# A change to a kernel

A Trainium2 kernel in raw Bass. Each change is traced through the code before it is run; then its result is given, and at the end why.

## The inputs

From the reference program:

~~~python
D_MODEL = 1024
BATCH = 1
SEQ = 512
DEPTH = 1
PLE_DIM = 256
HEAD_DIM = 64
D_CONF = 3 * D_MODEL // 8
D_SHORT = 3 * D_MODEL // 8
D_POOL = D_MODEL - D_CONF - D_SHORT
D_IN = 2 * D_CONF + 3 * D_SHORT + D_POOL
IN_SPLITS = tuple(int(v) for v in np.cumsum([D_CONF, D_CONF, D_SHORT, D_SHORT, D_SHORT]))
CONF_KERNEL = 31
SHORT_KERNEL = 3
POOL_WINDOWS = (2, 4, 8, 16)
N_POOL_GROUPS = len(POOL_WINDOWS)
POOL_GROUP = D_POOL // N_POOL_GROUPS
N_EXPERTS = 32
TOP_K = 4
D_EXPERT = D_MODEL
SWIGLU_LIMIT = 7.0
SWIGLU_ALPHA = 1.702
MOE_BLOCK = 128
LN_EPS = 1e-5
DEEPNORM_ALPHA = float((2 * DEPTH) ** 0.25)
DEEPNORM_BETA = float((8 * DEPTH) ** -0.25)
ATTN_WIDTH = D_MODEL // 2
ATTN_HEADS = 8
ATTN_HEAD_DIM = ATTN_WIDTH // ATTN_HEADS
DILATED_PAIRS = ((128, 1), (512, 4), (2048, 16))
ATTN_BLOCK = 128
ROPE_THETA = 10000.0
HGRN_WIDTH = D_MODEL - ATTN_WIDTH
HGRN_EXPAND = 128
HGRN_HEADS = HGRN_WIDTH // HGRN_EXPAND
HGRN_CHUNK = 16
NORM_EPS = 1e-6
def setup_inputs(seed=0):
    out = dict(first_inputs(seed))
    for name, value in second_inputs(seed + 1).items():
        if name != "x":
            out[name + "_2"] = value
    return out
def setup_inputs(seed=0):
    import zlib
    import numpy as np
    out = dict(_drawn_inputs(seed))
    spreads = {}
    factors = {'conv_a_b': 2.698,
     'ln_a_b': 3.908,
     'router_b': 2.71,
     'b_gate_up': 7.932,
     'b_down': 5.238,
     'norm1_w_2': 4.296,
     'hgrn_norm_w_2': 6.846,
     'norm2_w_2': 13.47,
     'final_norm_w_2': 7.444}
    for name, (base, spread) in spreads.items():
        noise = np.random.default_rng([zlib.crc32(name.encode()), seed]).standard_normal(out[name].shape)
        drawn = base * np.exp(spread * noise) if base else spread * noise
        out[name] = __import__('jax').numpy.asarray(drawn.astype(out[name].dtype))
    for name, factor in factors.items():
        out[name] = (out[name] * factor).astype(out[name].dtype)
    return out
~~~

## The kernel

This version passes the check below. Parts that the changes do not touch are left out, as marked.

~~~python
from contextlib import ExitStack
import numpy as np
import concourse.bass as bass
from concourse import mybir
ALU = mybir.AluOpType
ACT = mybir.ActivationFunctionType
AX = mybir.AxisListType
F32 = mybir.dt.float32
F32R = mybir.dt.float32r
I32 = mybir.dt.int32
U32 = mybir.dt.uint32
P = 128
S = 512
D = 1024
KT = D // P
TT = S // P
C_CONF = 384
NC_T = C_CONF // P
D_POOL = 256
CONV_A = 31
CONV_B = 3
POOL_PAD = 16
E = 32
TOPK = 4
ALPHA = float(2 ** 0.25)
LN_EPS = 1e-5
NORM_EPS = 1e-6
LIMIT = 7.0
SW_ALPHA = 1.702
TOP_GATE = float(LIMIT / (1.0 + np.exp(-SW_ALPHA * LIMIT)))
CAP = 96
BLOCKS = (S * TOPK + E * (CAP - 1)) // CAP
TABLE = BLOCKS + 2
LEAST_BLOCKS = -(-S * TOPK // CAP)
MAX_PER_EXPERT = -(-S // CAP)
META = 64
NB_META = 56
META_T = META - 1
META_LAST = META - 2
CHUNKS = 2
GU_PIECES = 8
PIECES = 12
ORDER = [0, 1, 10, 11, 2, 3, 4, 5, 6, 7, 8, 9]
PLACE = [ORDER.index(i) for i in range(PIECES)]
PAIRS = 4
HEADS = 8
DH = 64
SCALE = DH ** -0.5
HG_HEADS = 4
LEVELS = 9
AHEAD = 4
TILE_LEVELS = 7
VT_STEPS = [3 * KT, 3 * KT + 4, 4 * KT] + [4 * KT + (3 * n + 1) // 2 for n in range(1, 22)] + [8 * KT] * 9
VT_ORDER = [(g, k) for g in range(4) for k in range(KT)] \
    + [(g, k) for half in range(2) for g in (4, 5) for k in range(4 * half, 4 * half + 4)] \
    + [(g, k) for g in (6, 7) for k in range(KT)]
VT_DONE = [next(u for u in range(HEADS * TT) if VT_STEPS[u + 1] > VT_ORDER.index((g, KT - 1))) for g in range(3, 8)]
O_AT = [24, 26, 28, 30]
FFN = 2816
FFN_T = FFN // P
NEG = -1.0e30
RING = 6
CH = 4096
HW = CH // 2
PRE = 10
PRE_SLOT = [0, 1, 3, 0, 1, 2, 3, 5, 4, 3]
RING2 = 3
HALVES = 14
LAST_HALF = 4
AT_ROW = [q * S - P * (q * (q - 1) // 2) for q in range(TT + 1)]
AT_HEAD = AT_ROW[TT]
FFN_HALVES = FFN_T + FFN_T // 2
FRAW = 3
FPAIRS = 3
PAR = {}
# ... lines 76 to 82 left out
N_PAR = _at
class Steps:
    def __init__(self, eng, sem, base=0):
        self.eng, self.sem, self.base, self.n = eng, sem, base, 0
    def __call__(self, ins):
        self.mark(ins)
        self.wait()
    def mark(self, ins):
        ins.then_inc(self.sem, 1)
        self.n += 1
    def wait(self):
        self.eng.wait_ge(self.sem, self.base + self.n)
def build(nc, a):
    ctx = ExitStack()
    with ctx:
        def sb(name, shape, dt=F32):
            return ctx.enter_context(nc.sbuf_tensor(name, shape, dt))
        def sem(name):
            return ctx.enter_context(nc.semaphore(name))
        parts = [CH, CH, CH, CH, 2 * CH]
        with ExitStack() as alias:
            ring_r = [alias.enter_context(nc.sbuf_tensor(f"ring_r{n}", [P, w], F32R)) for n, w in enumerate(parts)]
            room_r = alias.enter_context(nc.sbuf_tensor("room_r", [P, 24576], F32R))
# ... lines 106 to 118 left out
        bank = [ctx.enter_context(nc.psum_tensor(f"bank{i}", [P, 512], F32)) for i in range(8)]
        def v(at, n):
            return room[:, at:at + n]
        def vr(at, n):
            return room_r[:, at:at + n]
        def ring_at(at, n, of=None):
            q = min(at // CH, 4)
            return (ring if of is None else of)[q][:, at - q * CH:at - q * CH + n]
        def slot(n):
            return ring_at(n * CH, CH)
        def pcol(name, n=0):
            return par[:, PAR[name] + n:PAR[name] + n + 1]
# ... lines 131 to 133 left out
        before = cst[:, 2 * P:3 * P]
# ... lines 135 to 138 left out
        zw_lo = [None, ring_at(CH, CH, ring_r), ring_at(3 * CH, CH, ring_r), ring_at(0, CH, ring_r), ring_at(CH, KT * P, ring_r)]
        zw_hi = [None, ring_at(2 * CH, CH, ring_r), vr(20480, CH), vr(0, CH), ring_at(CH + KT * P, KT * P, ring_r)]
        z = v(4096, 17 * S).rearrange("p (j t) -> p j t", j=17)
        UP = 544
        upad = v(12800, NC_T * UP).rearrange("p (i t) -> p i t", i=NC_T)
        cpad = v(14432, NC_T * 516).rearrange("p (i t) -> p i t", i=NC_T)
        PP = S + POOL_PAD
        ppad = v(15980, 2 * PP).rearrange("p (i t) -> p i t", i=2)
        invcnt = v(17036, 2 * S).rearrange("p (i t) -> p i t", i=2)
        pwin = v(18060, 2 * PP).rearrange("p (i t) -> p i t", i=2)
        mu_a = v(19116, S)
        rs_a = v(19628, S)
        AV, AG, CG, BV, BG, PL = [0, 2, 4], [1, 3, 5], [6, 8, 10], [7, 9, 11], [14, 15, 16], [12, 13]
        mixT = [z[:, j, :] for j in AV + BG + PL]
        hn = v(20480, TT * D).rearrange("p (i d) -> p i d", i=TT)
        acc = v(16384, TT * D).rearrange("p (i d) -> p i d", i=TT)
        hT = v(0, KT * S).rearrange("p (k t) -> p k t", k=KT)
        pT = v(15360, 2 * S).rearrange("p (k t) -> p k t", k=2)
        sgate = [v(22528 + n * S, S) for n in range(4)]
        pproj = [v(14336, S), v(14848, S), v(8192, S), v(8704, S)]
        bdn = v(11264, D)
        GT = v(9216, S)
        oh = v(9728, TT * TOPK * E).rearrange("p (i k e) -> p i k e", i=TT, k=TOPK)
        ohw = v(10240, TT * TOPK * E).rearrange("p (i k e) -> p i k e", i=TT, k=TOPK)
        mask = v(10752, TT * E).rearrange("p (i e) -> p i e", i=TT)
        gmat = v(10880, TT * E).rearrange("p (i e) -> p i e", i=TT)
        pos = v(11008, TT * E).rearrange("p (i e) -> p i e", i=TT)
        logit = v(11136, TT * E).rearrange("p (i e) -> p i e", i=TT)
        cmp_be = v(4096, NB_META * E)
        plet = v(6656, S)
        lgT = v(5888, S)
        braw = v(20480, 4 * 512)
        bias_tab = vr(12288, 4 * 512)
        sel_cur = vr(7680, CAP)
        sel_all = v(7808, NB_META)
        xg = v(4096, D)
        xT_hi = vr(0, KT * P).rearrange("p (k s) -> p k s", k=KT)
        xT_lo = vr(1024, KT * P).rearrange("p (k s) -> p k s", k=KT)
        up_sb = v(5120, 512)
        sig_sb = v(5632, 512)
        act_sb = [v(6144, 512), v(6656, 512)]
        actT_hi = vr(2048, KT * P).rearrange("p (k s) -> p k s", k=KT)
        actT_lo = vr(3072, KT * P).rearrange("p (k s) -> p k s", k=KT)
        y_sb = v(8192, D)
        raw_w = [ring_at(n * HW, HW) for n in range(PIECES)]
        w_lo = [ring_at(n * HW, HW, ring_r) for n in range(PIECES)]
        w_hi = [vr(at, HW) for at in (20480, 22528, 14336, 9216)]
        idx_tok = sb("idx_tok", [P, 1], U32)
        idx_row = sb("idx_row", [P, 1], U32)
        gate_cur = sb("gate_cur", [P, 1])
        places = sb("places", [P, TABLE, 4], U32)
        mv8 = sb("mv8", [P, TT, 8])
        mi8 = sb("mi8", [P, TT, 8], U32)
        mif = sb("mif", [P, TT, 8])
        gate = sb("gate", [P, TT, TOPK])
        gsum = sb("gsum", [P, TT])
        destf = sb("destf", [P, TT * TOPK])
        dest = sb("dest", [P, TT * TOPK], U32)
        cnt = v(7232, 4 * E).rearrange("p (n e) -> p n e", n=4)
        metaf = v(7168, META)
        stats = sb("stats", [P, 2, 6])
        mva = sb("mva", [P, TT, 2])
        rstd = sb("rstd", [P, 8])
        att_s = sb("att_s", [P, 3 * AHEAD])
        uT_hi = vr(0, KT * S).rearrange("p (k t) -> p k t", k=KT)
        uT_lo = [ring_at(4 * CH + HG_HEADS * AT_HEAD + n * S, S, ring_r) for n in range(6)] \
            + [ring_at(3 * CH + n * S, S, ring_r) for n in (0, 7)]
# ... lines 206 to 216 left out
        AT = ring_at(4 * CH, HG_HEADS * AT_HEAD)
# ... lines 218 to 228 left out
        QB = [0, P, 3 * P, 6 * P]
# ... lines 230 to 232 left out
        un2 = ring_at(4 * CH, CH).rearrange("p (i d) -> p i d", i=TT)
        u2T_hi = vr(0, KT * S).rearrange("p (k t) -> p k t", k=KT)
        u2T_lo = vr(20480, KT * S).rearrange("p (k t) -> p k t", k=KT)
        p_hi = [ring_at(n * CH, HW, ring_r) for n in range(RING2)]
        p_raw = [ring_at(n * CH + HW, HW) for n in range(RING2)]
# ... lines 238 to 246 left out
        h_dram = nc.dram_tensor("h_rows", (S, D), F32).ap()
        sum_dram = nc.dram_tensor("sum_rows", (S + CAP, D), F32).ap()
        slot_dram = nc.dram_tensor("slot_rows", (TABLE * CAP, 4), U32).ap()
        names = """xT_in consts_in xtok_in start_in ln1_rows_in late_in table_zeroed h_out scattered y_out z_ready z_evac
            pads_ready conv_ready sq_ready mean_ready var_ready std_ready ln_a_ready sgl_ready pool_in_ready
            pool_ready short_ready zhi_done zlo_done lgT_ready pool_out_ready mixT_ready mix_ready mix_evac v1_ready s1_ready hn_ready hT_done_a
            hT_done_v hnT_ready h_ready router_ready mask_ready pos_ready e_ready ex_ready meta_ready dest_ready
            gm_ready gT_ready GT_ready pleg_ready plep_ready ple_parts ple_evac bdn_ready bdn_done idx_in sum_begun
            idx_kept tok_kept rows_in bias_in bias_one bias_hi bias_split sel_ready hi_done lo_done used gate_done
            sig_done act_ready xt_ready x_hi x_lo turned act_hi act_lo y_copied ln2_rows_in fin_row_in c2_in s2_ready x2_ready ss_ready
            un_ready unT_ready uT_done_a uT_done_v p_ready p_evac hsig_ready rot_done fK_ready lv_ready lv_upd
# ... lines 258 to 271 left out
        def chunk_cols(n):
            return {4: KT * P, 9: 2 * D}.get(n, CH)
        def chunk(eng, n):
            q = PRE_SLOT[n]
            eng.wait_ge(chunk_in[q], 16 * PRE_SLOT[0:n + 1].count(q))
            return slot(q)
        def after(b, s):
            return b * PIECES + (s + 1)
        def landed(eng, b, s):
            i = ORDER[s]
            eng.wait_ge(raw_in[i], b * 16 if i >= 10 else b * 16 + 16)
        def counted(edge, s):
            return 3 if edge and s in (1, 2) else 1
        def at_cols(h, q, t, n):
            if t == q * P:
                at = (h * TT + q) * P
            else:
                at = HG_HEADS * S + h * (AT_HEAD - S) + AT_ROW[q] - q * P + t - (q + 1) * P
            return AT[:, at:at + n]
        def half_in(eng, h):
            q = h % RING2
            eng.wait_ge(chunk_in[q], 16 * (PRE_SLOT.count(q) + h // RING2 + 1))
        def out_rows(eng, n):
            q = 2 - n
            eng.wait_ge(chunk_in[q], 16 * (PRE_SLOT.count(q) + len(range(q, HALVES, RING2)) + 1))
            return slot(q).rearrange("p (k c) -> p k c", k=KT)
        def xt_bank(b, q):
            return bank[6 + q] if isinstance(b, int) and b == 0 else bank[q]
        def ffn_used(f):
            return 2 * f + 2 if f < FFN_T else 2 * FFN_T + (f - FFN_T) + 1
        block = ctx.enter_context(nc.Block())
        @block.sync
        def _(sp):
# ... lines 305 to 318 left out
            T = sp.value_load(meta[0:1, META_T:META_T + 1], min_val=LEAST_BLOCKS, max_val=BLOCKS)
            last = sp.value_load(meta[0:1, META_LAST:META_LAST + 1], min_val=LEAST_BLOCKS - 1, max_val=BLOCKS - 1)
            def block_loads(b, first):
                expert = sp.value_load(meta[0:1, bass.ts(b, 1)], min_val=0, max_val=E - 1)
                for i in range(PIECES):
                    if not first:
                        sp.wait_ge(s["used"], after(b, PLACE[i]) if i >= 10 else after(b - 1, PLACE[i]))
                    elif i == 6:
                        sp.wait_ge(s["plep_ready"], 2 * TT)
                    elif i == 8:
                        sp.wait_ge(s["pleg_ready"], 2 * TT)
                    sp.dma_start(raw_w[i], a["wmoe"][bass.ts(expert, 1), i].rearrange("o p n -> (o p) n"))\
                      .then_inc(raw_in[i], 16)
            block_loads(0, True)
            sp.wait_ge(s["h_ready"], 2 * TT)
            sp.dma_start(rowvec[:, 0:D], a["rows"][2:3, :].broadcast_to([P, D])).then_inc(s["ln2_rows_in"], 16)
            sp.dma_start(rowvec[:, D:2 * D], a["rows"][3:4, :].broadcast_to([P, D])).then_inc(s["ln2_rows_in"], 16)
            with sp.Fori(1, BLOCKS) as b:
                with sp.If(b < T):
                    block_loads(b, False)
            for n in range(HALVES):
                if n < RING2:
# ... lines 341 to 354 left out
            for f in range(FFN_HALVES):
# ... lines 356 to 363 left out
                if f == 2 * FRAW:
                    sp.wait_ge(s["o2_ready"], 2 * TT)
                    sp.dma_start(rowvec[:, 0:D], a["rows"][4:5, :].broadcast_to([P, D])).then_inc(s["fin_row_in"], 16)
            for i in range(TT):
                sp.wait_ge(s["out_ready"], i + 1)
# ... lines 369 to 371 left out
        def _(pool):
# ... lines 373 to 388 left out
            pool.dma_start(braw, a["bgu"]).then_inc(s["bias_in"], 16)
            pool.wait_ge(s["bias_in"], 16)
            up_bias = braw.rearrange("p (c h n) -> p c h n", c=CHUNKS, h=2)[0:2 * E, :, 1, :]
            pool.tensor_scalar(up_bias, up_bias, 1.0, None, ALU.add).then_inc(s["bias_one"], 1)
            pool.wait_ge(s["table_zeroed"], 16)
            pool.wait_ge(s["dest_ready"], 1)
            for i in range(TT):
                for k in range(TOPK):
                    c = i * TOPK + k
                    pool.indirect_dma_start(slot_dram, bass.IndirectOffsetOnAxis(ap=dest[:, c:c + 1], axis=0),
                                            pairs[:, 4 * c:4 * c + 4], None).then_inc(s["scattered"], 16)
            pool.wait_ge(s["scattered"], 16 * TT * TOPK)
            pool.dma_start(places_row, slot_dram.rearrange("(p n) o -> p (n o)", p=CAP)).then_inc(s["idx_in"], 16)
            pool.wait_ge(s["idx_in"], 16)
            pool.wait_ge(s["h_out"], 16 * TT)
            pool.wait_ge(s["meta_ready"], 3)
            T = pool.value_load(meta[0:1, META_T:META_T + 1], min_val=LEAST_BLOCKS, max_val=BLOCKS)
            def wait_counted(name, value):
                pool.wait_ge(s[name], value)
                pool.sem_inc(s["pool_waited"], 1)
            def gather(b):
                pool.tensor_copy(idx_tok[0:CAP, :], places[0:CAP, bass.ds(b, 1), 1]).then_inc(s["tok_kept"], 1)
                wait_counted("tok_kept", b + 1)
                pool.indirect_dma_start(xg[0:CAP, :], None, h_dram,
                                        bass.IndirectOffsetOnAxis(ap=idx_tok[0:CAP, :], axis=0))\
                    .then_inc(s["rows_in"], 16)
            def select(b):
                pool.tensor_copy(sel_cur, sel_all[:, bass.ds(b, 1)].broadcast_to([P, CAP])).then_inc(s["sel_ready"], 1)
            def keep_rows(b):
                pool.tensor_copy(idx_row[0:CAP, :], places[0:CAP, bass.ds(b, 1), 0]).then_inc(s["idx_kept"], 1)
                pool.tensor_copy(gate_cur[0:CAP, :], places[0:CAP, bass.ds(b, 1), 2].bitcast(F32)).then_inc(s["idx_kept"], 1)
            def rows_out(b):
                wait_counted("y_copied", b * 2 + 2)
                wait_counted("idx_kept", b * 2 + 2)
                pool.indirect_dma_start(sum_dram, bass.IndirectOffsetOnAxis(ap=idx_row[0:CAP, :], axis=0),
                                        y_sb[0:CAP, :], None, bounds_check=S + CAP - 1, compute_op=ALU.add)\
                    .then_inc(s["y_out"], 16)
            def block_pool(b, first):
                wait_counted("rows_in", b * 16 + 16)
                wait_counted("xt_ready", b + 1)
                gather(b + 1)
                if not first:
                    rows_out(b - 1)
                    wait_counted("y_out", b * 16)
                keep_rows(b)
                wait_counted("used", after(b, PLACE[4]))
                select(b + 1)
            gather(0)
            select(0)
            for i in range(TT):
                pool.wait_ge(s["bdn_done"], 2 * i + 2)
                pool.dma_start(sum_dram[i * P:(i + 1) * P, :], acc[:, i, :]).then_inc(s["sum_begun"], 16)
            block_pool(0, True)
            pool.wait_ge(s["sum_begun"], 16 * TT)
            with pool.Fori(1, BLOCKS + 1) as b:
                with pool.If(b <= T):
                    with pool.If(b < T):
                        block_pool(b, False)
                    with pool.If(b == T):
                        rows_out(b - 1)
        @block.scalar
        def _(act):
            act.dma_start(par[:, :], a["par"]).then_inc(s["consts_in"], 16)
            act.dma_start(cst[:, :], a["cst"]).then_inc(s["consts_in"], 16)
            act.dma_start(invcnt, a["invcnt"].rearrange("p (i t) -> p i t", i=2)).then_inc(s["consts_in"], 16)
            act.dma_start(poolw[:, :, :], a["poolw"].rearrange("p (i t) -> p i t", i=2)).then_inc(s["consts_in"], 16)
            act.dma_start(rw[:, :, :], a["rw"].rearrange("p (k e) -> p k e", k=KT)).then_inc(s["consts_in"], 16)
            act.dma_start(rb[:, :], a["rb"].broadcast_to([P, E])).then_inc(s["consts_in"], 16)
            act.dma_start(eiota[:, :], a["eiota"].broadcast_to([P, E])).then_inc(s["consts_in"], 16)
            act.dma_start(pairs[:, :].bitcast(I32), a["pairs"]).then_inc(s["consts_in"], 16)
            act.dma_start(blockid[:, :], a["blockid"].broadcast_to([P, META])).then_inc(s["consts_in"], 16)
            def z_hi(c):
                chunk(act, c)
                act.activation(zw_hi[c], zw_raw[c], ACT.Copy).then_inc(s["zhi_done"], 1)
            act.wait_ge(s["start_in"], 32)
            act.wait_ge(s["xT_in"], 32)
            act.activation(x_hi[:, 0:KT // 2, :], xT[:, 0:KT // 2, :], ACT.Copy).then_inc(s["zhi_done"], 1)
            act.activation(x_hi[:, KT // 2:KT, :], xT[:, KT // 2:KT, :], ACT.Copy).then_inc(s["zhi_done"], 1)
# ... lines 467 to 476 left out
            for r in range(2):
                act.dma_start(rowvec[:, r * D:(r + 1) * D], a["rows"][r:r + 1, :].broadcast_to([P, D]))\
                   .then_inc(s["ln1_rows_in"], 16)
            for i in range(NC_T):
# ... lines 481 to 504 left out
            act.activation(gate[:, :, :], gate[:, :, :], ACT.Exp).then_inc(s["ex_ready"], 1)
            def split_hi(b, s_, first=False, last=False):
                landed(act, b, s_)
                if not first or s_ >= 8:
# ... lines 509 to 521 left out
            def ple_gate(g):
                act.wait_ge(s["pleg_ready"], g + 1)
                if g >= 4:
                    act.wait_ge(s["ple_evac"], g - 3)
                act.activation(sgate[g % 4], bank[1 + g % 2][:, :], ACT.Sigmoid)
                act.wait_ge(s["plep_ready"], g + 1)
                act.activation(pproj[g % 4], bank[3 + g % 2][:, :], ACT.Copy).then_inc(s["ple_parts"], 1)
            act.wait_ge(s["h_ready"], 2 * TT)
            act.wait_ge(s["hnT_ready"], KT)
            def gathered_hi(b):
                act.wait_ge(s["xt_ready"], b + 1)
                for q in range(2):
                    ins = act.activation(xT_hi[:, 4 * q:4 * q + 4, 0:CAP],
                                         xt_bank(b, q)[:, 0:4 * CAP].rearrange("p (k s) -> p k s", k=4), ACT.Copy)
                ins.then_inc(s["x_hi"], 1)
            for g in range(2 * TT):
                if g == 2 * TT - 1:
                    act.wait_ge(s["pleg_ready"], 2 * TT)
                    gathered_hi(0)
                ple_gate(g)
                if g == 2 * TT - 2:
                    split_hi(0, 0, True)
                if g == 2:
                    act.wait_ge(s["gT_ready"], 1)
                    act.activation(GT[0:E, :], bank[6][0:E, :], ACT.Copy).then_inc(s["GT_ready"], 1)
                if g == 1:
                    act.wait_ge(s["bias_one"], 1)
                    act.activation(bias_tab, braw, ACT.Copy).then_inc(s["bias_hi"], 1)
            act.wait_ge(s["meta_ready"], 3)
            T = act.value_load(meta[0:1, META_T:META_T + 1], min_val=LEAST_BLOCKS, max_val=BLOCKS)
            def sigmoids(b, c):
                act.wait_ge(s["gate_done"], b * CHUNKS + (c + 1))
                act.activation(sig_sb[0:CAP, :], bank[2 * c][0:CAP, :], ACT.Sigmoid, scale=SW_ALPHA)\
                   .then_inc(s["sig_done"], 1)
            def turned_hi(b, c):
                act.wait_ge(s["turned"], b * CHUNKS + (c + 1))
                act.activation(actT_hi[:, 4 * c:4 * c + 4, 0:CAP],
                               bank[4 + c][:, 0:4 * CAP].rearrange("p (k s) -> p k s", k=4), ACT.Copy)\
                   .then_inc(s["act_hi"], 1)
            def outputs(b):
                act.wait_ge(s["used"], after(b + 1, 3))
                act.wait_ge(s["idx_kept"], b * 2 + 2)
                for n in range(2):
                    act.activation(y_sb[0:CAP, n * 512:(n + 1) * 512], bank[6 + n][0:CAP, :], ACT.Copy,
                                   scale=gate_cur[0:CAP, :]).then_inc(s["y_copied"], 1)
            def first_chunk(b, first=False):
                sigmoids(b, 0)
                split_hi(b, 9, first)
                split_hi(b, 10, first)
                turned_hi(b, 0)
                split_hi(b, 11, first)
            split_hi(0, 1, True)
            for s_ in range(4, 9):
                split_hi(0, s_, True)
            first_chunk(0, True)
            with act.Fori(1, BLOCKS + 1) as b:
                with act.If(b <= T):
# ... lines 579 to 596 left out
            def half_hi(h):
                half_in(act, h)
                act.activation(p_hi[h % RING2], p_raw[h % RING2], ACT.Copy).then_inc(s["fhi_done"], 1)
# ... lines 600 to 633 left out
            def vt_out(g):
                act.wait_ge(s["vt_ready"], g + 1)
                if g == 0:
                    act.wait_ge(s["lv_ready"], LEVELS + 1)
                act.activation(v_tok[:, g, :] if g < 4 else i_tok[:, g - 4, :], bank[6 + g % 2][:, :], ACT.Copy)\
                   .then_inc(s["vt_evac"], 1)
            def probs_out(u):
                i = u % TT
                act.wait_ge(s["pt_ready"], u + 1)
                if u >= TT:
                    act.wait_ge(s["pv_ready"], u - TT + 1)
                act.activation(pTa[i], bank[2 + u % 2][:, 0:(i + 1) * P], ACT.Copy).then_inc(s["pt_evac"], 1)
            def head_out(h):
                act.wait_ge(s["pv_ready"], TT * (h + 1))
                lo = (h % 2) * DH
                act.activation(mix_att[lo:lo + DH, h // 2, :], bank[5][lo:lo + DH, :], ACT.Copy)\
                   .then_inc(s["pv_evac"], 1)
            def hgrn_evac(j):
                act.wait_ge(s["o_ready"], j + 1)
                act.activation(on[:, j, :], bank[6][:, :], ACT.Copy)
                for h in range(HG_HEADS):
                    n = j * HG_HEADS + h
                    ins = act.activation(junk[:, h * P:(h + 1) * P], bank[6][:, h * P:(h + 1) * P], ACT.Square, accum_out=hms[:, n:n + 1])
                ins.then_inc(s["o_evac"], 1)
            def exps(u):
                i = u % TT
                act.wait_ge(s["sc_done"], u + 1)
                if u >= AHEAD:
                    act.wait_ge(s["pt_ready"], u - AHEAD + 1)
                act.activation(ex[i], sc[i], ACT.Exp, bias=att_s[:, i:i + 1], scale=-1.0,
                               accum_out=att_s[:, AHEAD + i:AHEAD + i + 1]).then_inc(s["e2_ready"], 1)
# ... lines 665 to 686 left out
            def ffn_hi(f):
                act.wait_ge(chunk_in[3 + f % FRAW], 16 * (PRE_SLOT.count(3 + f % FRAW) + f // FRAW + 1))
                if f >= FPAIRS:
                    act.wait_ge(s["f_ready"], ffn_used(f - FPAIRS))
                elif f >= 1:
                    act.wait_ge(s["o2_ready"], 2 * TT)
                act.activation(f_hi[f % FPAIRS], fraw_w[f % FRAW], ACT.Copy).then_inc(s["fhi_done"], 1)
            def tile_hi(k):
                act.wait_ge(s["f_evac"], k + 1)
                if k >= 4:
                    act.wait_ge(s["f_ready"], ffn_used(FFN_T + (k - 4) // 2))
                act.activation(kt_hi[:, k % 4, :], fact[:, k, :], ACT.Copy).then_inc(s["kt_hi"], 1)
# ... lines 699 to 730 left out
        def _(pe):
            def accumulate(out, pairs):
                n = len(pairs)
                for k, (lhsT, rhs) in enumerate(pairs):
                    ins = pe.matmul(out, lhsT, rhs, start=(k == 0), stop=(k == n - 1))
                return ins
            def product(out, x_hi, x_lo, w_hi, w_lo, start, stop):
                pe.matmul(out, x_hi, w_hi, start=start, stop=False, skip_group_check=True)
                pe.matmul(out, x_hi, w_lo, start=False, stop=False, skip_group_check=True)
                return pe.matmul(out, x_lo, w_hi, start=False, stop=stop, skip_group_check=True)
            pe.wait_ge(s["start_in"], 32)
            w0 = slot(0).rearrange("p (q k c) -> p q k c", q=2, k=KT)
            def first_tile(j, ks):
                for k in ks:
                    ins = pe.matmul(bank[j][:, :], w0[:, j // 2, k, j % 2 * P:(j % 2 + 1) * P], xT[:, k, :], start=(k == 0), stop=(k == KT - 1),
                                    skip_group_check=True)
                return ins
            for j in range(2):
# ... lines 749 to 755 left out
            def z_tile(j):
                c = j // 4
                pe.wait_ge(s["zlo_done"], 2 + c)
                pe.wait_ge(s["z_evac"], j - 3)
                hi, lo = (w[c].rearrange("p (k c) -> p k c", k=KT) for w in (zw_hi, zw_lo))
                at = (j % 4) * P
                for k in range(KT):
                    ins = product(bank[j % 4][:, :], hi[:, k, at:at + P], lo[:, k, at:at + P], x_hi[:, k, :], x_lo[:, k, :],
                                  k == 0, k == KT - 1)
                ins.then_inc(s["z_ready"], 1)
            def mix(g, tiles):
                i, n = divmod(g, 2)
                w = chunk(pe, 5 + n).rearrange("p (k c) -> p k c", k=KT)
                for k in tiles:
                    ins = pe.matmul(bank[g][:, :], mixT[k][:, i * P:(i + 1) * P], w[:, k, :], start=(k == NC_T),
                                    stop=(k == NC_T - 1), skip_group_check=True)
                return ins
            for j in range(4, 17):
# ... lines 774 to 808 left out
            def ple_proj(g):
                i, n = divmod(g, 2)
                w = chunk(pe, 9)[:, 0:2 * D].rearrange("p (k c) -> p k c", k=2)
                if g >= 2:
                    pe.wait_ge(s["ple_parts"], g - 1)
                accumulate(bank[3 + g % 2][:, :],
                           [(pT[:, k, i * P:(i + 1) * P], w[:, k, n * 512:(n + 1) * 512]) for k in range(2)])\
                    .then_inc(s["plep_ready"], 1)
            def ple_gate(g):
                i, n = divmod(g, 2)
                w = chunk(pe, 7 + n).rearrange("p (k c) -> p k c", k=KT)
                accumulate(bank[1 + g % 2][:, :], [(hT[:, k, i * P:(i + 1) * P], w[:, k, :]) for k in range(KT)])\
                    .then_inc(s["pleg_ready"], 1)
            def ple(g):
                ple_proj(g)
                ple_gate(g)
# ... lines 825 to 842 left out
            def gathered(b):
                pe.wait_ge(s["rows_in"], b * 16 + 16)
                for k in range(KT):
                    ins = pe.transpose(xt_bank(b, k // 4)[:, (k % 4) * CAP:(k % 4 + 1) * CAP],
                                       xg[0:CAP, k * P:(k + 1) * P], ident[0:CAP, 0:CAP])
                ins.then_inc(s["xt_ready"], 1)
            def bias_down(g):
                i, n = divmod(g, 2)
                if g >= 2:
                    pe.wait_ge(s["bdn_done"], g - 1)
                else:
                    pe.wait_ge(s["meta_ready"], 1)
                accumulate(bank[5 * (g % 2)][:, :], [(GT[0:E, i * P:(i + 1) * P], bdn[0:E, n * 512:(n + 1) * 512])])\
                    .then_inc(s["bdn_ready"], 1)
            ple(2)
            ple(3)
            pe.wait_ge(s["GT_ready"], 1)
            for g in range(4, 2 * TT):
                ple(g)
                if g == 2 * TT - 2:
                    gathered(0)
                bias_down(2 * g - 8)
                bias_down(2 * g - 7)
            pe.wait_ge(s["meta_ready"], 3)
            T = pe.value_load(meta[0:1, META_T:META_T + 1], min_val=LEAST_BLOCKS, max_val=BLOCKS)
            pe.wait_ge(s["ple_parts"], 2 * TT)
            pe.wait_ge(s["bdn_done"], 2 * TT)
            pe.wait_ge(s["bias_split"], 1)
            def turn(b, c):
                pe.wait_ge(s["act_ready"], b * CHUNKS + (c + 1))
                for r in range(4):
                    ins = pe.transpose(bank[4 + c][:, r * CAP:(r + 1) * CAP],
                                       act_sb[c][0:CAP, r * P:(r + 1) * P], ident[0:CAP, 0:CAP])
                ins.then_inc(s["turned"], 1)
            def biases(c):
                for h in range(2):
                    q = 2 * c + h
                    pe.matmul(bank[q][0:CAP, :], sel_cur, bias_tab[:, q * 512:(q + 1) * 512], start=True, stop=False,
                              skip_group_check=True)
            def gate_up(b, s_, first=False):
                i = ORDER[s_]
                c, at = divmod(i, 4)
                pe.wait_ge(s["lo_done"], after(b, s_))
                hi, lo = (w.rearrange("p (k h n) -> p k h n", k=2, h=2) for w in (w_hi[s_ % PAIRS], w_lo[i]))
                for q in range(2):
                    k = 2 * at + q
                    for h in range(2):
                        ins = product(bank[2 * c + h][0:CAP, :], xT_hi[:, k, 0:CAP], xT_lo[:, k, 0:CAP],
                                      hi[:, q, h, :], lo[:, q, h, :], False, k == KT - 1)
                        if k == KT - 1 and h == 0:
                            ins.then_inc(s["gate_done"], 1)
                ins.then_inc(s["used"], counted(first, s_))
            def down(b, s_, edge=False):
                i = ORDER[s_]
                d = i - GU_PIECES
                pe.wait_ge(s["lo_done"], after(b, s_))
                hi, lo = (w.rearrange("p (r c) -> p r c", r=2) for w in (w_hi[s_ % PAIRS], w_lo[i]))
                for r in range(2):
                    k = 2 * d + r
                    for n in range(2):
                        ins = product(bank[6 + n][0:CAP, :], actT_hi[:, k, 0:CAP], actT_lo[:, k, 0:CAP],
                                      hi[:, r, n * 512:(n + 1) * 512], lo[:, r, n * 512:(n + 1) * 512],
                                      k == 0, k == KT - 1)
                ins.then_inc(s["used"], counted(edge, s_))
            def rest_of_down(b, last=False):
                pe.wait_ge(s["act_lo"], b * CHUNKS)
                down(b, 2, last)
                down(b, 3)
            def block_pe(b, first):
                pe.wait_ge(s["x_lo"], b + 1)
                pe.wait_ge(s["sel_ready"], b + 1)
                biases(0)
                gate_up(b, 0, first)
                gate_up(b, 1, first)
                if not first:
                    rest_of_down(b)
                gate_up(b, 4)
                gate_up(b, 5)
                biases(1)
                gate_up(b, 6)
                gate_up(b, 7)
                turn(b, 0)
                gate_up(b, 8)
                gate_up(b, 9)
                gathered(b + 1)
                if not first:
                    pe.wait_ge(s["y_copied"], b * 2)
                pe.wait_ge(s["act_lo"], b * CHUNKS + 1)
                down(b, 10)
                down(b, 11)
                turn(b, 1)
            block_pe(0, True)
            with pe.Fori(1, BLOCKS + 1) as b:
                with pe.If(b <= T):
                    with pe.If(b < T):
                        block_pe(b, False)
                    with pe.If(b == T):
                        rest_of_down(b, True)
            pe.wait_ge(s["sel_ready"], T + 1)
            pe.wait_ge(s["y_copied"], T * 2)
            for i in range(TT):
# ... lines 944 to 948 left out
            def p_tile(j):
# ... lines 950 to 960 left out
                for k in range(KT):
                    if j == 0:
                        pe.wait_ge(s["uT_done_v"], k + 1)
                    ins = product(bank[j % 2][:, :], hi[:, k, c:c + P], lo[:, k, c:c + P], uT_hi[:, k, :], uT_lo[k],
                                  k == 0, k == KT - 1)
                ins.then_inc(s["p_ready"], 1)
            def level(n):
# ... lines 968 to 972 left out
                for h in range(HG_HEADS):
                    q0 = h * S
                    if n <= TILE_LEVELS:
                        for j in range(TT):
                            at = q0 + j * P
                            ins = pe.matmul(bank[2 + h][:, j * P:(j + 1) * P], hK[:, at:at + P], hQ[:, at:at + P],
                                            start=True, stop=True)
                    elif n == TILE_LEVELS + 1:
                        for j in range(2):
                            at = q0 + 2 * j * P
                            ins = pe.matmul(bank[2 + h][:, j * P:(j + 1) * P], hK[:, at:at + P],
                                            hQ[:, at + P:at + 2 * P], start=True, stop=True)
                    else:
                        for j in range(2):
                            ins = pe.matmul(bank[2 + h][:, 2 * j * P:2 * (j + 1) * P],
                                            hK[:, q0 + j * P:q0 + (j + 1) * P], hQ[:, q0 + 2 * P:q0 + 4 * P],
                                            start=True, stop=True)
                ins.then_inc(s["lv_ready"], 1)
            for j in range(8):
# ... lines 992 to 997 left out
            def vt_step(n):
                g, k = VT_ORDER[n]
                h = 10 + 2 * (g // 4) + k // 4
                pe.wait_ge(s["flo_done"], h + 1)
                hi, lo = (w[h % RING2].rearrange("p (k c) -> p k c", k=4)[:, k % 4, :] for w in (p_hi, p_lo))
                if k == 0 and g >= 2:
                    pe.wait_ge(s["vt_evac"], g - 1)
                i = g % 4
                ins = product(bank[6 + g % 2][:, :], uT_hi[:, k, i * P:(i + 1) * P], uT_lo[k][:, i * P:(i + 1) * P], hi, lo,
                              k == 0, k == KT - 1)
                if k == KT - 1:
                    ins.then_inc(s["vt_ready"], 1)
            def hgrn_out(j):
                pe.wait_ge(s["vt_evac"], 8)
                pe.wait_ge(s["lv_copied"], LEVELS + 1)
                if j >= 1:
                    pe.wait_ge(s["o_evac"], j)
                for h in range(HG_HEADS):
                    for q in range(j + 1):
                        ins = pe.matmul(bank[6][:, h * P:(h + 1) * P], at_cols(h, q, j * P, P),
                                        i_tok[:, q, h * P:(h + 1) * P], start=(q == 0), stop=(q == j), skip_group_check=True)
                ins.then_inc(s["o_ready"], 1)
            def hgrn_turn(j):
                pe.wait_ge(s["on_ready"], j // 2 + 1)
                if j >= 2:
                    pe.wait_ge(s["hmix_ready"], j - 1)
                for h in range(HG_HEADS):
                    ins = pe.transpose(bank[6 + j % 2][:, h * P:(h + 1) * P], on[:, j, h * P:(h + 1) * P], ident)
                ins.then_inc(s["oT_ready"], 1)
            def scores(u):
                h, i = divmod(u, TT)
                lo = (h % 2) * DH
                m = h // 2
                if u >= 2:
                    pe.wait_ge(s["sc_done"], u - 1)
                pe.matmul(bank[u % 2][:, 0:(i + 1) * P], qkT[lo:lo + DH, m, i * P:(i + 1) * P],
                          qkT[lo:lo + DH, 4 + m, 0:(i + 1) * P], start=True, stop=True).then_inc(s["sc_ready"], 1)
            def probs_T(u):
                h, i = divmod(u, TT)
                pe.wait_ge(s["pn_ready"], u + 1)
                if u >= 2:
                    pe.wait_ge(s["pt_evac"], u - 1)
                for j in range(i + 1):
                    ins = pe.transpose(bank[2 + u % 2][:, j * P:(j + 1) * P], ex[i][:, j * P:(j + 1) * P], ident)
                ins.then_inc(s["pt_ready"], 1)
            def values(u):
                h, i = divmod(u, TT)
                lo = (h % 2) * DH
                pe.wait_ge(s["pt_evac"], u + 1)
                if i == 0 and h >= 2:
                    pe.wait_ge(s["pv_evac"], h - 1)
                for j in range(i + 1):
                    ins = pe.matmul(bank[5][lo:lo + DH, i * P:(i + 1) * P], v_tok[:, j, h * DH:(h + 1) * DH],
                                    pTa[i][:, j * P:(j + 1) * P], start=(j == 0), stop=(j == i), skip_group_check=True)
                ins.then_inc(s["pv_ready"], 1)
            def w_out(g, first, last):
                i, n = divmod(g, 2)
                w = out_rows(pe, n)
                for k in range(first, last):
                    ins = pe.matmul(bank[g][:, :], mixed[k][:, i * P:(i + 1) * P], w[:, k, :], start=(k == 0), stop=(k == KT - 1),
                                    skip_group_check=True)
                if last == KT:
                    ins.then_inc(s["o2_ready"], 1)
# ... lines 1061 to 1134 left out
        def _(dve):
            step = Steps(dve, s["dve_steps"])
            def z_lo(c):
                dve.wait_ge(s["zhi_done"], 2 + c)
                dve.tensor_tensor(zw_lo[c], zw_raw[c], zw_hi[c].bitcast(F32), ALU.subtract).then_inc(s["zlo_done"], 1)
# ... lines 1140 to 1145 left out
            def shifted_sum(out, buf, lo, shift, hi=P):
                return dve.tensor_tensor(out[lo:hi], buf[lo:hi, POOL_PAD:PP], buf[lo:hi, POOL_PAD - shift:PP - shift],
                                         ALU.add)
            dve.wait_ge(s["consts_in"], 16 * 9)
            dve.wait_ge(s["pads_ready"], 1)
            def conv(i):
                dve.wait_ge(s["z_evac"], 2 * i + 2)
                step(dve.tensor_tensor(upad[:, i, CONV_A - 1:CONV_A - 1 + S], z[:, AV[i], :], z[:, AG[i], :], ALU.mult))
                o = z[:, AV[i], :]
                for k in range(CONV_A):
                    w = pcol("conv_a_w", i * CONV_A + k)
                    if k == 0:
                        step(dve.tensor_scalar(o, upad[:, i, 0:S], w, None, ALU.mult))
                    else:
                        step(dve.scalar_tensor_tensor(o, upad[:, i, k:k + S], w, o, ALU.mult, ALU.add))
                dve.tensor_scalar(o, o, pcol("conv_a_b", i), None, ALU.add).then_inc(s["conv_ready"], 1)
# ... lines 1162 to 1167 left out
            def short(i):
                dve.wait_ge(s["z_evac"], 8 + 2 * i)
                step(dve.tensor_tensor(cpad[:, i, CONV_B - 1:CONV_B - 1 + S], z[:, CG[i], :], z[:, BV[i], :], ALU.mult))
                o = z[:, CG[i], :]
                for k in range(CONV_B):
                    w = pcol("conv_b_w", i * CONV_B + k)
                    if k == 0:
                        step(dve.tensor_scalar(o, cpad[:, i, 0:S], w, None, ALU.mult))
                    else:
                        step(dve.scalar_tensor_tensor(o, cpad[:, i, k:k + S], w, o, ALU.mult, ALU.add))
# ... lines 1178 to 1207 left out
            def row_stats(i, src, ready):
                for q in range(2):
                    step.mark(dve.bn_stats(stats[:, q, :], src[:, q * 512:(q + 1) * 512]))
                step.wait()
                dve.bn_aggr(mva[:, i, :], stats[:, :, :].rearrange("p a b -> p (a b)")).then_inc(ready, 1)
# ... lines 1213 to 1283 left out
            dve.tensor_tensor(bias_tab[E:2 * E, :], braw[E:2 * E, :], bias_tab[E:2 * E, :].bitcast(F32), ALU.subtract)\
               .then_inc(s["bias_split"], 1)
            def split_lo(b, s_, edge=False):
                i = ORDER[s_]
                dve.wait_ge(s["hi_done"], after(b, s_))
                dve.tensor_tensor(w_lo[i], raw_w[i], w_hi[s_ % PAIRS].bitcast(F32), ALU.subtract)\
                   .then_inc(s["lo_done"], counted(edge, s_))
            dve.wait_ge(s["h_out"], 16 * TT)
            def gathered_lo(b):
                dve.wait_ge(s["x_hi"], b + 1)
                for q in range(2):
                    ins = dve.tensor_tensor(xT_lo[:, 4 * q:4 * q + 4, 0:CAP],
                                            xt_bank(b, q)[:, 0:4 * CAP].rearrange("p (k s) -> p k s", k=4),
                                            xT_hi[:, 4 * q:4 * q + 4, 0:CAP].bitcast(F32), ALU.subtract)
                ins.then_inc(s["x_lo"], 1)
            def gated(g):
                i, n = divmod(g, 2)
                part = acc[:, i, n * 512:(n + 1) * 512]
                dve.wait_ge(s["ple_parts"], g + 1)
                dve.tensor_tensor(plet, sgate[g % 4], pproj[g % 4], ALU.mult).then_inc(s["ple_evac"], 1)
                dve.wait_ge(s["ple_evac"], g + 1)
                dve.wait_ge(s["h_ready"], 2 * i + 2)
                step(dve.scalar_tensor_tensor(part, part, ALPHA, plet, ALU.mult, ALU.add))
            def biased(g):
                part = acc[:, g // 2, g % 2 * 512:(g % 2 + 1) * 512]
                dve.wait_ge(s["bdn_ready"], g + 1)
                dve.tensor_tensor(part, part, bank[5 * (g % 2)][:, :], ALU.add).then_inc(s["bdn_done"], 1)
# ... lines 1311 to 1321 left out
            T = dve.value_load(meta[0:1, META_T:META_T + 1], min_val=LEAST_BLOCKS, max_val=BLOCKS)
            def turned_lo(b, c):
                dve.wait_ge(s["act_hi"], b * CHUNKS + (c + 1))
                dve.tensor_tensor(actT_lo[:, 4 * c:4 * c + 4, 0:CAP],
                                  bank[4 + c][:, 0:4 * CAP].rearrange("p (k s) -> p k s", k=4),
                                  actT_hi[:, 4 * c:4 * c + 4, 0:CAP].bitcast(F32), ALU.subtract)\
                   .then_inc(s["act_lo"], 1)
            def activations(b, c):
                own = Steps(dve, s["moe_dve"], b * (2 * CHUNKS) + 2 * c)
                up, sig = up_sb[0:CAP, :], sig_sb[0:CAP, :]
                dve.wait_ge(s["used"], after(b, 5 + 4 * c))
                own.mark(dve.tensor_scalar(up, bank[2 * c + 1][0:CAP, :], 1.0 - LIMIT, 1.0 + LIMIT, ALU.max, ALU.min))
                dve.wait_ge(s["sig_done"], b * CHUNKS + (c + 1))
                own(dve.tensor_tensor(sig, bank[2 * c][0:CAP, :], sig, ALU.mult))
                dve.scalar_tensor_tensor(act_sb[c][0:CAP, :], sig, TOP_GATE, up, ALU.min, ALU.mult)\
                   .then_inc(s["act_ready"], 1)
            def first_chunk(b, first=False):
                activations(b, 0)
                split_lo(b, 9, first)
                split_lo(b, 10, first)
                turned_lo(b, 0)
                split_lo(b, 11, first)
# ... lines 1344 to 1364 left out
            def combine(i):
                dve.wait_ge(sum_in[i], 16)
                row_stats(i, acc[:, i, :], s["v1_ready"])
            def second_norm(i):
                if i == 0:
                    dve.wait_ge(s["ln2_rows_in"], 32)
                dve.wait_ge(s["v1_ready"], TT + i + 1)
                dve.scalar_tensor_tensor(acc[:, i, :], acc[:, i, :], mva[:, i, 0:1], rowvec[:, 0:D], ALU.subtract, ALU.mult)\
                   .then_inc(s["x2_ready"], 1)
                dve.wait_ge(s["s2_ready"], i + 1)
                step(dve.reciprocal(rstd[:, i:i + 1], rstd[:, i:i + 1]))
                dve.wait_ge(s["x2_ready"], 2 * i + 1)
                dve.scalar_tensor_tensor(h2[:, i, :], acc[:, i, :], rstd[:, i:i + 1], rowvec[:, D:2 * D], ALU.mult, ALU.add)\
                   .then_inc(s["x2_ready"], 1)
            def first_rms(i):
                dve.wait_ge(s["ss_ready"], 2 * i + 2)
                step(dve.reciprocal(rstd[:, 4 + i:5 + i], rstd[:, 4 + i:5 + i]))
                dve.tensor_scalar(un[:, i, :], h2[:, i, :], rstd[:, 4 + i:5 + i], None, ALU.mult).then_inc(s["un_ready"], 1)
            def half_lo(h):
                dve.wait_ge(s["fhi_done"], h + 1)
                dve.tensor_tensor(p_lo[h % RING2], p_raw[h % RING2], p_hi[h % RING2].bitcast(F32), ALU.subtract)\
                   .then_inc(s["flo_done"], 1)
# ... lines 1387 to 1425 left out
            def rotate(m):
                dve.wait_ge(s["p_evac"], m + 1)
                if m == 0:
                    dve.wait_ge(s["c2_in"], 32)
                step.mark(dve.tensor_tensor(qkT[:, m, :], raw[:, m % 2, :], cosT, ALU.mult))
                dve.wait_ge(swap_in[m % 2], 64 * (m // 2 + 1))
                step(dve.tensor_tensor(swp[:, m % 2, :], swp[:, m % 2, :], sinT, ALU.mult))
                dve.tensor_tensor(qkT[:, m, :], qkT[:, m, :], swp[:, m % 2, :], ALU.add).then_inc(s["rot_done"], 1)
            for n in range(LEVELS + 1):
# ... lines 1435 to 1439 left out
                elif n < LEVELS:
                    L = 1 << (n - 1)
# ... lines 1442 to 1444 left out
                    N = HG_HEADS * S // (2 * L)
# ... lines 1446 to 1477 left out
            def masked(u):
                i = u % TT
                w = (i + 1) * P
                dve.wait_ge(s["sc_ready"], u + 1)
                dve.tensor_tensor_reduce(sc[i], bank[u % 2][:, 0:w], madd[:, S - w:S], -SCALE, -NEG * 4,
                                         ALU.add, ALU.min, att_s[:, i:i + 1]).then_inc(s["sc_done"], 1)
            def weighted(u):
                i = u % TT
                total = att_s[:, AHEAD + i:AHEAD + i + 1]
                dve.wait_ge(s["e2_ready"], u + 1)
                step(dve.reciprocal(total, total))
                dve.tensor_scalar(ex[i], ex[i], total, None, ALU.mult).then_inc(s["pn_ready"], 1)
# ... lines 1490 to 1511 left out
            def ffn_lo(f):
                dve.wait_ge(s["fhi_done"], HALVES + f + 1)
                dve.tensor_tensor(f_lo[f % FPAIRS], fraw_w[f % FRAW], f_hi[f % FPAIRS].bitcast(F32), ALU.subtract)\
                   .then_inc(s["flo_done"], 1)
            def tile_lo(k):
                dve.wait_ge(s["kt_hi"], k + 1)
                dve.tensor_tensor(kt_lo[:, k % 4, :], fact[:, k, :], kt_hi[:, k % 4, :].bitcast(F32), ALU.subtract)\
                   .then_inc(s["kt_lo"], 1)
# ... lines 1520 to 1559 left out
def constants():
# ... lines 1561 to 1585 left out
    for n in range(TILE_LEVELS):
        L = 1 << n
# ... lines 1588 to 1590 left out
def kernel(**inputs):
# ... lines 1592 to 1594 left out
    def cols(w, tiles):
        w = w.reshape(w.shape[0] // P, P, -1, P)[:, :, tiles, :]
        return w.transpose(1, 0, 2, 3).reshape(P, -1)
    def per_channel(w):
        n = w.shape[0]
        return w.reshape(n, -1, P).transpose(2, 1, 0).reshape(P, -1)
    def pack(chunks):
        out = np.zeros((len(chunks), P, CH), np.float32)
        for n, c in enumerate(chunks):
            out[n, :, 0:c.shape[1]] = c
        return out
# ... lines 1606 to 1629 left out
    arrays["par"] = np.concatenate(
        [per_channel(x["conv_a_w"][0]), per_channel(x["conv_a_b"]), per_channel(x["ln_a_g"]), per_channel(x["ln_a_b"]),
# ... lines 1632 to 1634 left out
         np.tile(np.array([[LN_EPS, NORM_EPS]], np.float32), (P, 1)), c.pop("expert")], axis=1)
# ... lines 1636 to 1654 left out
    for k, val in arrays.items():
        handles[k[3:]] = nc.dram_tensor(k, val.shape, mybir.dt.from_np(val.dtype), kind="ExternalInput").ap()
    handles["out"] = nc.dram_tensor("out_0", (S, D), F32, kind="ExternalOutput").ap()
# ... lines 1658 to 1661 left out
~~~

## The check

Each version is built for the chip and then run in the instruction-level simulator with its race detector on. The run must end, and the outputs must be finite and agree with the reference within bounds. A version can fail by a data race, a semaphore race, a deadlock, NaN or inf, wrong values, a read of memory that it has not written, or a refusal by the build. The simulator fills memory that was never written with NaN and refuses most reads of bytes that still belong to an earlier tile.

## Change 1, to the kernel above

~~~diff
--- before.py
+++ after.py
@@ -169,7 +169,8 @@
         lgT = v(5888, S)
         braw = v(20480, 4 * 512)
         bias_tab = vr(12288, 4 * 512)
-        sel_cur = vr(7680, CAP)
+        sel_cur = vr(7680, P)
+        spare_cols = vr(0, 4 * KT * P).rearrange("p (k s) -> p k s", k=4 * KT)[:, :, CAP:P]
         sel_all = v(7808, NB_META)
         xg = v(4096, D)
         xT_hi = vr(0, KT * P).rearrange("p (k s) -> p k s", k=KT)
@@ -413,7 +414,7 @@
                                         bass.IndirectOffsetOnAxis(ap=idx_tok[0:CAP, :], axis=0))\
                     .then_inc(s["rows_in"], 16)
             def select(b):
-                pool.tensor_copy(sel_cur, sel_all[:, bass.ds(b, 1)].broadcast_to([P, CAP])).then_inc(s["sel_ready"], 1)
+                pool.tensor_copy(sel_cur, sel_all[:, bass.ds(b, 1)].broadcast_to([P, P])).then_inc(s["sel_ready"], 1)
             def keep_rows(b):
                 pool.tensor_copy(idx_row[0:CAP, :], places[0:CAP, bass.ds(b, 1), 0]).then_inc(s["idx_kept"], 1)
                 pool.tensor_copy(gate_cur[0:CAP, :], places[0:CAP, bass.ds(b, 1), 2].bitcast(F32)).then_inc(s["idx_kept"], 1)
@@ -434,8 +435,11 @@
                 wait_counted("used", after(b, PLACE[4]))
                 select(b + 1)
             gather(0)
-            select(0)
-            for i in range(TT):
+            for i in range(TT):
+                if i == TT - 1:
+                    pool.wait_ge(s["pleg_ready"], 2 * TT)
+                    step(pool.memset(spare_cols, 0.0))
+                    select(0)
                 pool.wait_ge(s["bdn_done"], 2 * i + 2)
                 pool.dma_start(sum_dram[i * P:(i + 1) * P, :], acc[:, i, :]).then_inc(s["sum_begun"], 16)
             block_pool(0, True)
@@ -877,7 +881,7 @@
             def biases(c):
                 for h in range(2):
                     q = 2 * c + h
-                    pe.matmul(bank[q][0:CAP, :], sel_cur, bias_tab[:, q * 512:(q + 1) * 512], start=True, stop=False,
+                    pe.matmul(bank[q][:, :], sel_cur, bias_tab[:, q * 512:(q + 1) * 512], start=True, stop=False,
                               skip_group_check=True)
             def gate_up(b, s_, first=False):
                 i = ORDER[s_]
@@ -887,7 +891,7 @@
                 for q in range(2):
                     k = 2 * at + q
                     for h in range(2):
-                        ins = product(bank[2 * c + h][0:CAP, :], xT_hi[:, k, 0:CAP], xT_lo[:, k, 0:CAP],
+                        ins = product(bank[2 * c + h][:, :], xT_hi[:, k, :], xT_lo[:, k, :],
                                       hi[:, q, h, :], lo[:, q, h, :], False, k == KT - 1)
                         if k == KT - 1 and h == 0:
                             ins.then_inc(s["gate_done"], 1)
@@ -900,7 +904,7 @@
                 for r in range(2):
                     k = 2 * d + r
                     for n in range(2):
-                        ins = product(bank[6 + n][0:CAP, :], actT_hi[:, k, 0:CAP], actT_lo[:, k, 0:CAP],
+                        ins = product(bank[6 + n][:, :], actT_hi[:, k, :], actT_lo[:, k, :],
                                       hi[:, r, n * 512:(n + 1) * 512], lo[:, r, n * 512:(n + 1) * 512],
                                       k == 0, k == KT - 1)
                 ins.then_inc(s["used"], counted(edge, s_))
~~~

### Trace

1. Hunks, in order.
   - Hunk 1: `sel_cur` grows from 96 to 128 words at 7680. `spare_cols` is new: a view of room words 0 to 4096, 32 groups of 128, columns 96 to 127 of each.
   - Hunk 2: `select` fills 128 columns of `sel_cur` and still increments `sel_ready`.
   - Hunk 3: `select(0)` moves into the `sum_dram` loop at i = 3, after a new wait `pleg_ready >= 8` and a new `memset(spare_cols, 0.0)` wrapped in `step`.
   - Hunk 4: `biases` writes all 128 partitions of banks 0 to 3.
   - Hunk 5: `gate_up` takes 128 stationary columns of `xT_hi` and `xT_lo`, again into all of banks 0 to 3.
   - Hunk 6: `down` does the same with `actT_hi` and `actT_lo` into banks 6 and 7.

2. Space of `sel_cur`. It now covers 7680 to 7808, and `sel_all = v(7808, NB_META)` begins exactly at its end. The other printed neighbours are `metaf` 7168 to 7232, `cnt` 7232 to 7360, `plet` 6656 to 7168 and `y_sb` from 8192. None meets words 7776 to 7808. Tile j = 7 of `z` (7680 to 8192) lies below, but it is BV[0], consumed by `short(0)` long before `meta_ready` reaches 3, which the pool awaits. The 96-word version already overlaid that same tile. No overlap with a live printed buffer.

3. Coverage of `spare_cols`. KT * P = 1024, so 4 * 1024 words are 32 groups. Groups 0 to 7 are `xT_hi` (at 0), 8 to 15 `xT_lo` (1024), 16 to 23 `actT_hi` (2048), 24 to 31 `actT_lo` (3072). Each `[:, k, 0:CAP]` writer fills columns 0 to 95, and the memset fills 96 to 127 on all 128 partitions. Every column of the new reads `xT_hi[:, k, :]` and `actT_hi[:, k, :]` therefore has a writer. The names are F32R views of one room and the memset goes through the F32R view too.

4. Does the memset destroy live data? `hT = v(0, KT * S)` occupies exactly words 0 to 4096 and is read by `ple_gate` on the PE. The last such read is g = 7, whose final matmul increments `pleg_ready` to 8. The Trainium skill's TensorE page states that MATMULs start and complete in program order, so every earlier PE read of `hT` is also finished. The pool waits for 8 before the memset. The wait closes it for the printed readers.

5. Does the memset race with ScalarE? At g = 7 `act` also waits `pleg_ready` 8 and then runs `gathered_hi(0)`, so the memset and this write may run together. `act` writes `xT_hi[:, 4*q:4*q+4, 0:CAP]`, words 0 to 95 of each group; the memset touches 96 to 127. DVE's `gathered_lo(0)` writes words 0 to 95 of groups 8 to 15. The byte sets are disjoint, so nothing needs ordering.

6. Does the PE read the zeros only after they land? `step` marks the memset and waits on its increment, and only then comes `select(0)`, whose copy raises `sel_ready` to 1. `block_pe(0)` runs `pe.wait_ge(s["sel_ready"], b + 1)` ahead of `biases(0)`, `gate_up` and `down`. The pool name `step` would be defined among lines 373 to 388, which are left out. The printed `step` on DVE is local to that function. The class `Steps` is usable on any engine; the unseen definition cannot be settled here.

7. Can the moved `select(0)` deadlock? The pool passes `bdn_done` 2, 4, 6 for i = 0 to 2.
   - The PE at g = 4, 5, 6 issues `bias_down` 0 to 5, with nothing there waiting on `sel_ready`.
   - `gathered(0)` at g = 6 needs `rows_in` 16, and `gather(0)` is still before the loop.
   - At g = 7 `ple_proj` needs `ple_parts` 6, supplied by `act` for g = 0 to 5 with no pool dependence in the moved code. Then `pleg_ready` becomes 8 and the pool proceeds.
   - The printed first wait on `sel_ready` is in `block_pe(0)`, after `bdn_done` 8.
   
   The order is acyclic.

8. Reuse of `sel_cur` in later trips. `select(b + 1)` waits `used >= after(b, PLACE[4])`. ORDER.index(4) = 6, so the value is 12b + 7. For b = 0 the increments are 1 (s 0), 3 (s 1), then s 4, 5, 6, making 7. Both `biases(0)` and `biases(1)` come before `gate_up(b, 6)` on the PE, so all reads of the 128 columns are complete. For b = 1, s 2 and s 3 supply their own increments and s 6 reaches 19 = 12 + 7. At the end, `rest_of_down(T - 1, True)` does not read `sel_cur`. `sel_ready` still totals T + 1, as the PE later expects.

9. PSUM partitions 96 to 127. Earlier readers of all 128 partitions must be done before the wider writes.
   - Banks 1 to 4: sigmoids and projections, closed by `ple_parts` 8.
   - Banks 0 and 5: `biased`, closed by `bdn_done` 8.
   - Banks 6 and 7: `xt_bank(0, q)`, closed by `x_lo` 1, which follows `x_hi`.
   - For b >= 1 the transposed rows sit in banks 0 and 1 and are read on all partitions; `x_lo >= b + 1` precedes `biases(0)`.
   - Banks 2 and 3: activation readers take 0:CAP of the same banks, and the narrower writes needed the same ordering, through `turn` waiting on `act_ready`.
   - Banks 6 and 7 in later blocks: `y_copied >= 2b` precedes `down(b, 10)`.
   
   The skill's PSUM page asks for guarding by bank × quadrant; the added quadrant 3 is guarded by these same waits.

10. Accumulation bits. `biases` has `start=True` over all four quadrants and the full 512 columns, then `product(..., False, ...)` adds. `down` starts at k = 0 only, over all of bank 6 + n. No other printed matmul writes banks 6 or 7 between pieces 8 and 11, because `gathered(b + 1)` for integer b + 1 >= 1 and the runtime b go to banks 0 and 1. For quadrant 3, writer and starter have the same extent. No stale sum.

11. Values. Rows 96 to 127 of banks 0 to 3 get the bias plus zero products, finite; those of banks 6 and 7 get zero. Readers use `[0:CAP]`: `sigmoids`, `activations`, `outputs`. `turn` reads `act_sb[c][0:CAP]` and writes 96 columns, so the zeros persist through block T. Output rows are unaffected by extra stationary columns, since each column is its own output partition.

12. Do the zeros survive the loop? Printed writers inside it include `xg` 4096 to 5120, `up_sb`, `sig_sb`, `act_sb` up to 7168, `sel_cur` 7680 to 7808, `y_sb` from 8192, and `w_hi` at 9216, 14336, 20480, 22528. None is below 4096. `uT_hi` reuses the words only after the MoE, and its writers were already ordered behind reads of columns 0 to 95 by the same matmuls.

13. Legality. GpSimd writes SBUF only. The memset pattern is [128, 32, 32] with unit inner step and 4-byte elements. Stationary operands are 128 columns, the array's width, and each output is one bank. How the builder treats a memset into F32R is not stated by the Trainium skill.

14. Weighing. The riskiest new access is the PE's read of columns 96 to 127. It is closed by `step(pool.memset(spare_cols, 0.0))` ahead of `select(0)`, with `pe.wait_ge(s["sel_ready"], b + 1)`. The overwrite of `hT` is closed by `pool.wait_ge(s["pleg_ready"], 2 * TT)`. What remains is the unseen pool `step` and the F32R memset. The forecast is a pass.

Verdict before the run: it passes the check (chance of passing: 83 in 100).

### Result

The version was refused by the build.

~~~text
AssertionError: memset: ap has dtype dt.float32r, which MEMSET cannot write (the compiler back end fails NEFF generation with NCC_IXCG864, an ISA check); memset a float32 bitcast of the access pattern instead, ap.bitcast(dt.float32), which fills it with the constant's float32 bits (a float32r matmul truncates the low 12 mantissa bits of whatever the tile holds)
  line 1662, in kernel: build(nc, handles)
  line 372, in build: @block.gpsimd
  line 441, in _: step(pool.memset(spare_cols, 0.0))
~~~

## Why change 1 failed

Another version passed the same check. Against the failing version:

~~~diff
--- before.py
+++ after.py
@@ -438,7 +438,7 @@
             for i in range(TT):
                 if i == TT - 1:
                     pool.wait_ge(s["pleg_ready"], 2 * TT)
-                    step(pool.memset(spare_cols, 0.0))
+                    step(pool.memset(spare_cols.bitcast(F32), 0.0))
                     select(0)
                 pool.wait_ge(s["bdn_done"], 2 * i + 2)
                 pool.dma_start(sum_dram[i * P:(i + 1) * P, :], acc[:, i, :]).then_inc(s["sum_begun"], 16)
~~~

`spare_cols = vr(0, 4 * KT * P)...` is cut from `room_r`, which `vr` slices and which is declared with dtype `F32R`. So `step(pool.memset(spare_cols, 0.0))` hands the memset a float32r access pattern. The builder's rule, given by the message and by no skill page, is that MEMSET cannot write that dtype: "ap has dtype dt.float32r, which MEMSET cannot write". The assertion is raised while `build` traces the `@block.gpsimd` body, before any wait, race or value can be examined.

Two things in the change combine: the view was made with `vr` rather than `v`, and a memset was chosen to fill it. Other instructions in the kernel do write through F32R views, such as `act.activation(xT_hi...)` and `pool.tensor_copy(sel_cur, ...)`; the message's rule concerns MEMSET alone.

The repair's one line, `spare_cols.bitcast(F32)`, keeps the address, shape and order and changes only the dtype the memset sees. That cures the refusal rather than hiding it: the constant is 0.0, whose float32 bits are all zero, so the truncation of the low 12 mantissa bits that the message mentions changes nothing. The repaired version passed, so the wider matmuls and the moved `select(0)` meet the check.

On a chip. The build refuses this version, so no program exists and nothing reaches a chip.

The trace in hindsight. Step 13 went wrong. It tested the pattern shape and the element size, then wrote "How the builder treats a memset into F32R is not stated by the Trainium skill" and left the operand's dtype open; step 14 named the F32R memset as a remainder and still forecast a pass. It was assumed that a 4-byte dtype which activations and copies may write is one a memset may write too.

The printed code gave a warning: the passing kernel's DVE reads cast these views back, as in `xT_hi[:, 4 * q:4 * q + 4, 0:CAP].bitcast(F32)`, and its printed F32R destinations are written by activations, copies and subtractions, none by a memset. That pointed to the doubtful operand but did not prove the rule, which the message supplies.

Step 3 noted that "the memset goes through the F32R view too" without checking it against the instruction; that was the fault. Step 6's doubt about `step` is settled: the passing version uses the same name. Two slips did no harm. Step 8 names `rest_of_down(T - 1, True)`, but the code calls `rest_of_down(b, True)` at `b == T`. Step 12's "None is below 4096" overlooks the loop's writes to `xT_hi`, `xT_lo`, `actT_hi` and `actT_lo`, which lie below 4096 but touch only columns `0:CAP`, so the zeros do survive.

To carry over. When a change adds a memset on a float32r view, check the operand's dtype against that instruction: the message refuses MEMSET on float32r and asks for a float32 bitcast, even where copies and activations write the same view.
